# A change to a kernel

A Trainium2 kernel in raw Bass. Each change is traced through the code before it is run; then its result is given, and at the end why.

## The inputs

From the reference program:

~~~python
D_MODEL = 2048
BATCH = 1
SEQ = 256
DEPTH = 1
ATTN_WIDTH = D_MODEL // 2
HEAD_DIM = 64
N_Q_HEADS = ATTN_WIDTH // HEAD_DIM
N_KV_HEADS = 2
GROUP = N_Q_HEADS // N_KV_HEADS
KV_WIDTH = N_KV_HEADS * HEAD_DIM
WINDOW = 128
BLOCK = 128
RNN_WIDTH = D_MODEL - ATTN_WIDTH
RNN_HEAD_DIM = 128
N_RNN_HEADS = RNN_WIDTH // RNN_HEAD_DIM
CHUNK = 64
MIX_WIDTH = ATTN_WIDTH + RNN_WIDTH
D_FF = 4 * D_MODEL
IN_WIDTH = ATTN_WIDTH + 2 * KV_WIDTH + 4 * RNN_WIDTH
SPLITS = tuple(int(s) for s in np.cumsum([ATTN_WIDTH, KV_WIDTH, KV_WIDTH,
                                           RNN_WIDTH, RNN_WIDTH, RNN_WIDTH]))
EPS = 1e-6
DEPTH_2 = 2
MIX = D_MODEL
D_MLA = MIX // 2
D_CONV = MIX - D_MLA
N_HEADS = 8
NOPE_DIM = 128
ROPE_DIM = 64
V_DIM = D_MLA // N_HEADS
QK_DIM = NOPE_DIM + ROPE_DIM
Q_LORA = 512
KV_LORA = 256
ROPE_THETA = 10000.0
Q_BLOCK = 128
CONV_K = 31
IN_COLS = Q_LORA + KV_LORA + ROPE_DIM + D_MLA + 2 * D_CONV + D_CONV
_drawn_inputs = setup_inputs
def setup_inputs(seed=0):
    out = dict(first_inputs(seed))
    for name, value in second_inputs(seed + 1).items():
        if name != "x":
            out[name + "_2"] = value
    return out
def setup_inputs(seed=0):
    import zlib
    import numpy as np
    out = dict(_drawn_inputs(seed))
    spreads = {}
    factors = {'rnn_lb_logits': 8.0,
     'ada_b_2': 4.919,
     'norm_g_2': 3.803,
     'q_lat_g_2': 8.0,
     'kv_lat_g_2': 8.0,
     'q_norm_g_2': 8.0,
     'k_norm_g_2': 8.0,
     'glu_b_2': 8.0,
     'dw_b_2': 8.0,
     'conv_ln_g_2': 5.493,
     'conv_ln_b_2': 8.0,
     'b_pw_2': 8.0}
    for name, (base, spread) in spreads.items():
        noise = np.random.default_rng([zlib.crc32(name.encode()), seed]).standard_normal(out[name].shape)
        drawn = base * np.exp(spread * noise) if base else spread * noise
        out[name] = __import__('jax').numpy.asarray(drawn.astype(out[name].dtype))
    for name, factor in factors.items():
        out[name] = (out[name] * factor).astype(out[name].dtype)
    return out
~~~

## The kernel

This version passes the check below. Parts that the changes do not touch are left out, as marked.

~~~python
from contextlib import ExitStack
import numpy as np
import concourse.bass as bass
from concourse import mybir
F32 = mybir.dt.float32
F32R = mybir.dt.float32r
U32 = mybir.dt.uint32
I32 = mybir.dt.int32
ACT = mybir.ActivationFunctionType
ALU = mybir.AluOpType
AX = mybir.AxisListType
EPS = 1e-6
NRAW = 4
TAPS = (4, 3)
ADA_OUT = 8
NHL = 4
# ... lines 17 to 20 left out
    at, out = 0, {}
# ... lines 22 to 64 left out
        tt = np.array([b * 2 * m + m + i for b in range(64 // m) for i in range(m)])[None, :]
# ... lines 66 to 69 left out
    at, out = 0, {}
# ... lines 71 to 87 left out
    def __init__(self, e, signals):
        self.e, self.signals, self.passed = e, signals, {}
    def wait_ge(self, name, value):
        if self.passed.get(name, 0) < value:
            self.passed[name] = value
            self.e.wait_ge(self.signals[name], value)
class Course:
    def __init__(self, chunks, split, adaptive):
        self.chunks, self.split, self.adaptive = chunks, split, adaptive
        self.halves = [(i, k0, min(2, nk - k0), w, k0 + 2 >= nk) for i, (kind, _, nk, w, *_) in enumerate(chunks)
                       if kind == "w" for k0 in range(0, nk, 2)]
        self.strands, self.half, self.cut, self.opened = [], 0, 0, 0
        self.turn, self.held = 0, None
    def small_bank(self):
        self.turn += 1
        if 4 + self.turn % 4 == self.held:
            self.turn += 1
        return 4 + self.turn % 4
    def start(self, strand):
        self.strands.append(strand)
        return strand
    def beat(self, n=1):
        for strand in list(self.strands):
            for _ in range(n):
# ... lines 112 to 119 stand in the diff
            elif self.cut < self.half + NHL:
# ... lines 121 to 126 stand in the diff
        for j in range(n.first, n.first + n.count):
            _, _, nk, w, _ = self.halves[j]
            assert j == self.half and w == n.width and j < self.cut
# ... lines 130 to 136 stand in the diff
    def tap_steps(self, L, c0):
        yield range(4)
# ... lines 139 to 142 left out
            n, turn = n + k, turn + 1
    def drain(self, *strands):
# ... lines 145 to 153 stand in the diff
        for n in ("w_in2", "w_q_up", "w_kv_up", "w_pw", "w_out2"):
            sizes[f"{n}_{layer}"] = sizes[n]
    chunks, order = [], []
    adaptive = [(layer, third, k) for layer in range(2) for third in range(3) for k in range(16)]
    turn = 0
    def weights(tensor, which, k0=0, k1=None, pair=None):
        nonlocal turn
        kts, widths = sizes[tensor]
        for g in which:
            w = widths[g]
            order.append((tensor, g, k0, k1 or kts, kts, w, turn % 2 if pair is None else pair))
            turn += pair is None
            for k in range(k0, k1 or kts, 4):
                nk = min(4, kts - k)
                a = kts * 128 * sum(widths[:g]) + k * 128 * w
                chunks.append(("w", t[tensor][a:a + 128 * nk * w].rearrange("(p w) -> p w", p=128), nk, w))
    def spread(n, *parts):
        n0 = len(chunks)
        for tensor, which in parts:
            weights(tensor, which)
        fresh = chunks[n0:]
        del chunks[n0:]
        for q, c in enumerate(fresh):
            chunks.append(c)
            for _ in range((q + 1) * n // len(fresh) - q * n // len(fresh)):
                layer, third, k = adaptive.pop(0)
                at = 128 * (48 * layer + 16 * third + k)
# ... lines 181 to 189 stand in the diff
        weights(f"w_in2_{layer}", (5, 4))
        weights(f"w_q_up_{layer}", range(3))
        weights(f"w_in2_{layer}", (6, 7, 8, 9))
# ... lines 193 to 200 left out
    group, first, stored, taken, before = {}, 0, 0, 0, {}
    for tensor, g, k0, k1, kts, w, pair in order:
# ... lines 203 to 218 stand in the diff
    return chunks, group
# ... lines 220 to 226 stand in the diff
    "rope_v rope_t up_relu up_sq up_h up_l "
# ... lines 228 to 234 stand in the diff
    m = {}
    def sb(c, name, shape, dt=F32):
        m[name] = c.enter_context(nc.sbuf_tensor(name, shape, dt))
    sb(ctx, "X", [128, 2, 2048])
    sb(ctx, "HTh", [128, 16, 256], F32R)
    sb(ctx, "HTl", [128, 16, 256], F32R)
# ... lines 241 to 247 left out
    sb(ctx, "CN", [128, nconst])
    sb(ctx, "Y", [128, 2, 2048])
# ... lines 250 to 254 left out
    sb(ctx, "ST", [128, 64])
    sb(ctx, "MODC", [128, 2, 3, 16])
    for i in range(8):
        m[f"PS{i}"] = ctx.enter_context(nc.psum_tensor(f"PS{i}", [128, 512], F32))
    sb(ctx, "VT", [128, 4, 256])
# ... lines 260 to 281 left out
    with ExitStack() as c:
        sb(c, "GB1", [128, 2048])
        sb(c, "SJ", [128, 512])
# ... lines 285 to 290 stand in the diff
        sb(c, "KV", [128, 3, 256])
        with ExitStack() as d:
# ... lines 293 to 298 left out
                sb(f, "GT", [128, 2048])
                sb(f, "OH", [128, 8, 256], F32R)
                sb(f, "OL", [128, 8, 256], F32R)
# ... lines 302 to 316 left out
def views(m):
    col, place = columns()[0], constant_places()[0]
    def pk(name):
        a, n = col[name]
        return m["PK"][:, a:a + n]
    def cn(name):
        a, n = place[name]
        return m["CN"][:, a:a + n]
    return pk, cn
def bc_tok(v, n):
# ... lines 327 to 335 stand in the diff
    pe = Queue(e, signals)
    pk, cn = views(m)
    ident, ones = cn("ident"), cn("ones")
    bank = [m[f"PS{i}"] for i in range(8)]
    free = {}
    HTh, HTl, Y, VT = m["HTh"], m["HTl"], m["Y"], m["VT"]
# ... lines 342 to 345 left out
    course = Course(chunks, split, adaptive)
    def small():
        b = course.small_bank()
        if b in free:
            pe.wait_ge(*free[b])
# ... lines 351 to 356 stand in the diff
        if n.pair >= 2 and n.k0 == 0:
            for b in (2 * n.pair, 2 * n.pair + 1):
                pe.wait_ge(*free[b])
        bk = [bank[2 * n.pair], bank[2 * n.pair + 1]]
        kt = n.k0
        for j, nk in course.begin(n):
            wh, wl, w = m[f"WH{j % NHL}"], m[f"WL{j % NHL}"], n.width
            pe.wait_ge("split", j + 1)
            for kk in range(nk):
                pe.wait_ge(*ready(kt))
                first, final = kt == 0, kt == n.kts - 1
                ah, al = act_h(kt), act_l(kt)
                for i in range(cols or 0):
                    sh = wh[:, kk * w + 128 * i:kk * w + 128 * i + 128]
                    sl = wl[:, kk * w + 128 * i:kk * w + 128 * i + 128]
                    out = bk[i // 2][:, 256 * (i % 2):256 * (i % 2) + 256]
# ... lines 373 to 389 stand in the diff
            free[2 * n.pair] = free[2 * n.pair + 1] = n.taken
    def tile_of(name, first=0):
        return lambda kt: m[name][:, first + kt, :]
    hidden = tile_of("HTh"), tile_of("HTl")
    def turn(q):
# ... lines 395 to 407 stand in the diff
    def attention():
        QA, KA, VA, S, PT = m["QA"], m["KA"], m["VA"], m["S"], m["PT"]
# ... lines 410 to 448 left out
        free[b] = ("att_ms", 1)
# ... lines 450 to 487 left out
    def head_outputs():
        HS, SR = m["HS"], m["S"][:, :, 0:256]
# ... lines 490 to 525 left out
    def rope_tables():
        yield
        yield
# ... lines 529 to 551 left out
    def heads(L):
        QP, KV, HS, SQR = m["QP"], m["KV"], m["HS"], m["SQR"]
# ... lines 554 to 631 left out
        while any(strand in course.strands for strand in taps):
# ... lines 633 to 639 left out
        free[b] = ("n_mean", L + 1)
# ... lines 641 to 648 left out
        free[b] = ("n_ms", 2 * L + 1)
# ... lines 650 to 683 left out
    side_h = course.start(head_outputs())
    for g in range(2):
# ... lines 686 to 705 stand in the diff
            products(group[f"w_in2_{L}", g], *hidden, h, cols=4)
        taps = [course.start(convolution(L, 0))]
# ... lines 708 to 728 left out
        mla = tile_of("OH"), tile_of("OL"), lambda kt: ("o_l", 4 * L + kt // 2 + 1)
        for cg in range(2):
            products(group[f"w_out2_{L}", cg, "half"], *mla, rows=(0, 512))
        course.drain(side, norm)
# ... lines 733 to 743 stand in the diff
    pk, cn = views(m)
    ident = cn("ident")
    mask_words = cn("masks").bitcast(U32)
    bank = [m[f"PS{i}"] for i in range(8)]
    X, Y, ST, HTh, HTl, VT = m["X"], m["Y"], m["ST"], m["HTh"], m["HTl"], m["VT"]
    MODC, HS, MXB = m["MODC"], m["HS"], m["MXB"]
    col = columns()[0]
    def tt(name, out, a, b, op):
        return e.tensor_tensor(out, a, b, op).then_inc(signals[name], 1)
# ... lines 753 to 756 left out
    def adaptive(i):
# ... lines 758 to 762 left out
        e.scalar_tensor_tensor(raw[:, :], raw[:, :], 1.0, m["CB"][:, :], ALU.mult, ALU.mult,
                               accum_out=mod[:, k:k + 1]).then_inc(signals["ada"], 1)
        if k == 15:
            a = col[f"ada_b{layer}"][0] + 16 * third
            dve.wait_ge("pk", 16)
            dve.wait_ge("ada", n)
            tt("ada_col", mod, mod, m["PK"][:, a:a + 16], ALU.add)
# ... lines 770 to 797 stand in the diff
            if q < 2:
                dve.wait_ge("ht_h", 16 * q + kt + 1)
                e.scalar_tensor_tensor(HTl[:, kt, :], b[:, 0:256], gain[:, kt:kt + 1], HTh[:, kt, :].bitcast(F32),
                                       ALU.mult, ALU.subtract).then_inc(signals["ht_l"], 1)
            else:
                dve.wait_ge("ht_v", 16 * (q - 2) + kt + 1)
# ... lines 804 to 809 stand in the diff
        RB, OA = MXB, m["QA"]
# ... lines 811 to 983 left out
    def head_outputs():
        HS = m["HS"]
# ... lines 986 to 1019 left out
    def rope_tables():
        COS, SIN, KQ = m["COS"], m["SIN"], MXB
# ... lines 1022 to 1117 left out
    def heads(L):
        KV, HS, SQR, COS, SIN = m["KV"], m["HS"], m["SQR"], m["COS"], m["SIN"]
# ... lines 1120 to 1216 left out
    def channel_norm(L, taps):
        UG, MU, RV = m["UG"], m["R2"], MXB
        while any(strand in course.strands for strand in taps):
# ... lines 1220 to 1223 left out
        e.tensor_scalar(MU[:, :], b[:, 0:256], 1.0 / 1024, None, ALU.mult).then_inc(signals["n_mean"], 1)
# ... lines 1225 to 1232 left out
        e.tensor_scalar(RV[:, :], b[:, 0:256], 1.0 / 1024.0, EPS, ALU.mult, ALU.add).then_inc(signals["n_ms"], 1)
# ... lines 1234 to 1238 left out
        for f in range(0, 8, 2):
            dve.wait_ge("p_h", 8 * L + f // 2 + 1)
            tt("p_l", HTl[:, 8 + f:10 + f, :], UG[:, f:f + 2, :], HTh[:, 8 + f:10 + f, :].bitcast(F32), ALU.subtract)
            yield
    def gate_rows(L):
# ... lines 1244 to 1271 stand in the diff
    course.group(group["w_in", 0])
    side_a = course.start(attention())
# ... lines 1274 to 1290 left out
    for q, (first, src) in enumerate(((0, m["QA"]), (8, m["FR"]))):
        for i in (0, 4):
# ... lines 1293 to 1331 stand in the diff
            course.group(n)
            dve.wait_ge("half_done", n.done)
            dve.wait_ge("uz", L + 1)
            dve.wait_ge(*group[f"w_in2_{L}", g + 1].taken)
# ... lines 1336 to 1364 left out
        for cg in range(2):
# ... lines 1366 to 1368 left out
        for g in range(2):
# ... lines 1370 to 1378 left out
            op.then_inc(signals["taken"], 1)
            for i in range(4 * g, 4 * g + 4, 2):
                dve.wait_ge("p_h", 8 * L + 4 + i // 2 + 1)
# ... lines 1382 to 1397 stand in the diff
    pk, cn = views(m)
    bank = [m[f"PS{i}"] for i in range(8)]
    X, Y, ST, HTh, HTl, VT = m["X"], m["Y"], m["ST"], m["HTh"], m["HTl"], m["VT"]
    MODC, HS, MXB = m["MODC"], m["HS"], m["MXB"]
    def split(j, i, k0, nk, w, final):
        act.wait_ge(f"raw{i % NRAW}", 16 * (i // NRAW + 1))
        if j >= NHL:
            act.wait_ge("half_done", j - NHL + 1)
        e.activation(m[f"WH{j % NHL}"][:, 0:nk * w], m[f"RAW{i % NRAW}"][:, k0 * w:(k0 + nk) * w],
                     ACT.Copy).then_inc(signals["high"], 1)
    def adaptive(i):
        pass
    course = Course(chunks, split, adaptive)
# ... lines 1411 to 1422 stand in the diff
            gain = pk(("mix_pre", "mlp_pre")[q])
        else:
            act.wait_ge("gc", L + 1)
            act.wait_ge("ada_col", 3 * L + 2)
        for kt in range(16):
            b = small()
            act.wait_ge("turned", 16 * q + kt + 1)
            if q < 2:
                e.activation(HTh[:, kt, :], b[:, 0:256], ACT.Copy, scale=gain[:, kt:kt + 1]).then_inc(
                    signals["ht_h"], 1)
            else:
                e.activation(HTh[:, kt, :], b[:, 0:256], ACT.Identity, scale=ST[:, kt:kt + 1],
                             bias=MODC[:, L, 0, kt:kt + 1])
                if kt >= 4:
# ... lines 1437 to 1444 stand in the diff
        for g in range(2):
            while ("query", g) not in flags:
# ... lines 1447 to 1544 left out
    def head_outputs():
        HS, SR = m["HS"], m["S"][:, :, 0:256]
# ... lines 1547 to 1570 left out
    def rope_tables():
        act.wait_ge("att_out", 8)
        act.wait_ge("r_done", 2)
        e.dma_start(HS[:, :].bitcast(I32), t["positions"].broadcast_to([128, 256])).then_inc(signals["pos"], 16)
        yield
        yield
        act.wait_ge("rope_v", ROPE_STEPS)
        e.activation(m["COS"][:, :], m["COS"][:, :], ACT.Sin)
        e.activation(m["SIN"][:, :], m["SIN"][:, :], ACT.Sin).then_inc(signals["rope_t"], 2)
# ... lines 1580 to 1619 left out
    def heads(L):
        QP, KV, HS, SQR = m["QP"], m["KV"], m["HS"], m["SQR"]
# ... lines 1622 to 1687 left out
        while any(strand in course.strands for strand in taps):
# ... lines 1689 to 1723 left out
    def store_R(n, dst):
        act.wait_ge("half_done", n.done)
        for i in range(2):
            op = e.activation(dst(i), bank[2 * n.pair + i][:, :], ACT.Copy)
        op.then_inc(signals["stored"], 1)
    def store_biased(n, dst, func, bias):
        act.wait_ge("half_done", n.done)
        for f in range(4):
# ... lines 1732 to 1758 stand in the diff
    e.dma_start(m["SINK"][:, :], t["sinks"].broadcast_to([128, 16])).then_inc(signals["sink"], 16)
    QA, KA, VA, FR, QR = m["QA"], m["KA"], m["VA"], m["FR"], m["QR"]
# ... lines 1761 to 1796 left out
    for first, src, name, ready in ((0, QA, "att_out", (4, 8)), (8, FR, "r_done", (1, 2))):
        for i in (0, 4):
            act.wait_ge(name, ready[i // 4])
            e.activation(HTh[:, first + i:first + i + 4, :], src[:, i:i + 4, :], ACT.Copy).then_inc(
                signals["mix_h"], 1)
    act.wait_ge("mix_l", 4)
# ... lines 1803 to 1852 stand in the diff
            n = group[f"w_in2_{L}", g]
# ... lines 1854 to 1893 left out
        for cg in range(2):
            course.group(group[f"w_out2_{L}", cg, "half"])
        course.drain(side, norm)
        for g in range(2):
            course.group(group[f"w_pw_{L}", g])
            for i in range(4 * g, 4 * g + 4, 2):
# ... lines 1900 to 1912 stand in the diff
    nconst = constant_places()[1]
    halves, adaptive, emptied = 0, 0, []
    for kind, _, nk, *_ in chunks:
        if kind == "w":
            halves += (nk + 1) // 2
            emptied.append(("split", halves))
# ... lines 1919 to 1926 stand in the diff
        if i >= NRAW:
            sp.wait_ge(*emptied[i - NRAW])
        e.dma_start(m[f"RAW{i % NRAW}"][:, 0:nk * w], src).then_inc(signals[f"raw{i % NRAW}"], 16)
    for cg in range(4):
# ... lines 1931 to 1941 left out
        signals = {name: ctx.enter_context(nc.semaphore(name)) for name in SIGNALS}
# ... lines 1943 to 1967 left out
        cols = w[:, c:c + n] if order is None else w[:, order[c:c + n]]
# ... lines 1969 to 2003 left out
    pk = np.zeros((128, ncol), np.float32)
    def put(name, v):
        at, n = col[name]
# ... lines 2007 to 2045 left out
~~~

## The check

Each version is built for the chip and then run in the instruction-level simulator with its race detector on. The run must end, and the outputs must be finite and agree with the reference within bounds. A version can fail by a data race, a semaphore race, a deadlock, NaN or inf, wrong values, a read of memory that it has not written, or a refusal by the build. The simulator fills memory that was never written with NaN and refuses most reads of bytes that still belong to an earlier tile.

## Change 1, to the kernel above

~~~diff
--- before.py
+++ after.py
@@ -112,8 +112,8 @@
                 if next(strand, "end") == "end":
                     self.strands.remove(strand)
                     break
-    def cut_ahead(self):
-        while self.opened < len(self.chunks):
+    def cut_ahead(self, most=99):
+        while self.opened < len(self.chunks) and most:
             if self.chunks[self.opened][0] == "a":
                 self.adaptive(self.opened)
                 self.opened += 1
@@ -121,6 +121,7 @@
                 self.split(self.cut, *self.halves[self.cut])
                 self.opened += self.halves[self.cut][-1]
                 self.cut += 1
+                most -= 1
             else:
                 break
     def begin(self, n):
@@ -130,7 +131,8 @@
             yield j, nk
             self.half += 1
             self.beat()
-            self.cut_ahead()
+            if not (n.staggered and j >= n.done - 2):
+                self.cut_ahead()
     def group(self, n):
         for _ in self.begin(n):
             pass
@@ -145,9 +147,10 @@
         while any(s in self.strands for s in strands):
             self.beat()
 class Group:
-    def __init__(self, first, count, k0, kts, width, pair, taken, before):
+    def __init__(self, first, count, k0, kts, width, pair, taken, before, staggered):
         self.first, self.count, self.k0, self.kts, self.width = first, count, k0, kts, width
         self.pair, self.taken, self.before, self.done = pair, taken, before, first + count
+        self.staggered = staggered
 def weight_course(t):
     sizes = weight_groups()
     for layer in range(2):
@@ -181,9 +184,12 @@
                 chunks.append(("a", t["ada_w"][at:at + 128, :], 1, 2048, (layer, third, k)))
     weights("w_in", MIX_ORDER)
     weights("w_out", range(1))
-    spread(ADA_OUT, ("w_out", range(1, 4)))
-    spread(len(adaptive), ("w_up", range(8)), ("w_down", range(4)), ("w_up", range(8, 16)),
-           ("w_down", range(4, 8)))
+    spread(ADA_OUT, ("w_out", range(1, 3)))
+    weights("w_out", (3,))
+    weights("w_up", (0,))
+    spread(len(adaptive), ("w_up", range(1, 8)), ("w_down", range(4)), ("w_up", range(8, 16)),
+           ("w_down", range(4, 7)))
+    weights("w_down", (7,))
     for layer in range(2):
         weights(f"w_in2_{layer}", (1, 0, 3, 2))
         weights(f"w_kv_up_{layer}", range(4))
@@ -203,16 +209,22 @@
         count = (k1 - k0 + 1) // 2
         mark = None
         if k1 == kts:
-            if tensor[:4] == "w_pw" or tensor[:6] == "w_out2" or (tensor == "w_down" and g >= 4) or (
-                    tensor[:5] == "w_in2" and g in (0, 4)):
+            if tensor[:4] == "w_pw" or (tensor[:5] == "w_in2" and g in (0, 4)):
                 taken += 1
                 mark = ("taken", taken)
+            elif tensor[:6] == "w_out2":
+                mark = ("g_mul", 8 * int(tensor[7]) + 2 * g + 2)
+            elif tensor == "w_out":
+                mark = ("y_gain", 2 * g + 2)
+            elif tensor == "w_down" and g >= 4:
+                mark = ("y_sum", 2 * g - 6)
             elif tensor == "w_up":
                 mark = ("up_relu", 2 * g + 2)
             else:
                 stored += 1
                 mark = ("stored", stored)
-        n = Group(first, count, k0, kts, w, pair, mark, None if k0 else before.get(pair))
+        staggered = (tensor, g) in (("w_out", 3), ("w_down", 7)) or (tensor[:6] == "w_out2" and g == 3)
+        n = Group(first, count, k0, kts, w, pair, mark, None if k0 else before.get(pair), staggered)
         before[pair] = mark
         group[(tensor, g) if k1 == kts else (tensor, g, "half")] = n
         first += count
@@ -220,7 +232,7 @@
 SIGNALS = (
     "raw0 raw1 raw2 raw3 x0 x1 pk id cn c sink gain pos out "
     "high split half_done stored taken ada ada_col c_act "
-    "mean_sum mean root rstd xs turned ht_v ht_h ht_l x_sq x_up mix_h mix_l y_sq y_gain "
+    "warm mean_sum mean root rstd xs turned ht_v ht_h ht_l x_sq x_up x_wide x_row mix_h mix_l tile0 y_sum y_sq y_gain "
     "score score_in top top_neg soft_exp soft_sink soft_add probs pt_mm pt pv oa att_sq att_ss att_ms att_root att_out "
     "ones_row lb lb_sig r_sig r_f r_log r_key r_cum r_last r_att r_diag r_gap r_exp0 r_edge r_cross r_ax "
     "r_diff r_exp r_pair r_level r_head r_out r_sq r_ss r_ms r_root r_wide r_unit r_done "
@@ -228,7 +240,7 @@
     "gc uz taps0 taps1 l_sq l_ss l_rms l_root l_mul l_h l_l "
     "q_rope_sq h_sq h_sum h_rope_sum h_ms h_root h_gain h_rot h_sin h_rope h_wide h_apply "
     "a_score a_in a_top a_exp a_add a_probs a_tp a_pt a_pv a_out o_h o_l "
-    "n_sum n_mean n_sub n_sq n_ss n_ms n_root n_scale n_silu p_h p_l pw g_mm g_row x2"
+    "n_sum n_mean n_sub n_sq n_ss n_ms n_root n_scale n_silu p_h p_l pw g_mm g_row g_mul x2"
 ).split()
 def tiles(nc, ctx):
     ncol, nconst = columns()[1], constant_places()[1]
@@ -285,6 +297,7 @@
     with ExitStack() as c:
         sb(c, "Uh", [128, 32, 256], F32R)
         sb(c, "Ul", [128, 32, 256], F32R)
+        sb(c, "XR", [128, 256])
     with ExitStack() as c:
         sb(c, "UV", [128, 8, 286])
         sb(c, "UG", [128, 8, 256])
@@ -327,9 +340,9 @@
     return v.rearrange("p (o t) -> p o t", o=1).broadcast_to([128, n, 256])
 def flat(v):
     return v.rearrange("p a b -> p (a b)")
+X_LATE = ((), (), (1,), (2,), (3,), (4, 5), (6,), (7,))
 PARTS = (slice(0, 128), slice(128, 384))
-X_SQ = (2, 6, 10, 18)
-SQUARES = ((44, 1), (44, 2), (44, 2), (44, 4))
+TURNED_BY = ((2, 4, 6, 8), (5, 6, 7, 8), (3, 4, 6, 8), (5, 6, 7, 8))
 V4 = "p (h c t) -> p h c t"
 def tensor_program(e, m, signals, plan):
     chunks, group = plan
@@ -351,6 +364,40 @@
         return b
     def mm(b, c0, c1, lhs, rhs, st, sp, rows=slice(0, 128)):
         return e.matmul(bank[b][rows, c0:c1], lhs, rhs, start=st, stop=sp, skip_group_check=True)
+    def row_products(bk, cols, rows, tt, ah, al, wh, wl, at, first, final):
+        c, width = rows
+        sh, sl = ah[:, 128 * tt:128 * tt + 128], al[:, 128 * tt:128 * tt + 128]
+        mh, ml = wh[:, at + c:at + c + width], wl[:, at + c:at + c + width]
+        out = bk[1][:, width * tt:width * tt + width] if cols else bk[tt][:, 0:width]
+        st = first and not (cols and tt)
+        e.matmul(out, sh, mh, start=st, stop=False, skip_group_check=True)
+        e.matmul(out, sh, ml, start=False, stop=False, skip_group_check=True)
+        return e.matmul(out, sl, mh, start=False, stop=final, skip_group_check=True)
+    def staggered(n, act_h, act_l, ready):
+        if n.before:
+            pe.wait_ge(*n.before)
+        if n.pair >= 2:
+            for b in (2 * n.pair, 2 * n.pair + 1):
+                pe.wait_ge(*free[b])
+        bk = [bank[2 * n.pair], bank[2 * n.pair + 1]]
+        def tile(j, nk, tt):
+            for kk in range(nk):
+                kt = 2 * (j - n.first) + kk
+                op = row_products(bk, None, (0, n.width), tt, act_h(kt), act_l(kt), m[f"WH{j % NHL}"],
+                                  m[f"WL{j % NHL}"], kk * n.width, kt == 0, kt == n.kts - 1)
+            return op
+        for j, nk in course.begin(n):
+            pe.wait_ge("split", j + 1)
+            for kk in range(nk):
+                pe.wait_ge(*ready(2 * (j - n.first) + kk))
+            op = tile(j, nk, 0)
+            if j == n.done - 1:
+                op.then_inc(signals["tile0"], 1)
+            if j > n.first:
+                tile(j - 1, 2, 1).then_inc(signals["half_done"], 1)
+        tile(j, nk, 1).then_inc(signals["half_done"], 1)
+        if n.pair >= 2:
+            free[2 * n.pair] = free[2 * n.pair + 1] = n.taken
     def products(n, act_h, act_l, ready, cols=None, rows=None):
         if n.before:
             pe.wait_ge(*n.before)
@@ -373,17 +420,8 @@
                     e.matmul(out, sh, ah, start=first and i % 2 == 0, stop=False, skip_group_check=True)
                     e.matmul(out, sh, al, start=False, stop=False, skip_group_check=True)
                     op = e.matmul(out, sl, ah, start=False, stop=final, skip_group_check=True)
-                if rows:
-                    c, width = rows
-                    for tt in range(2):
-                        sh, sl = ah[:, 128 * tt:128 * tt + 128], al[:, 128 * tt:128 * tt + 128]
-                        mh = wh[:, kk * w + c:kk * w + c + width]
-                        ml = wl[:, kk * w + c:kk * w + c + width]
-                        out = bk[1][:, width * tt:width * tt + width] if cols else bk[tt][:, 0:width]
-                        st = first and not (cols and tt)
-                        e.matmul(out, sh, mh, start=st, stop=False, skip_group_check=True)
-                        e.matmul(out, sh, ml, start=False, stop=False, skip_group_check=True)
-                        op = e.matmul(out, sl, mh, start=False, stop=final, skip_group_check=True)
+                for tt in range(2) if rows else ():
+                    op = row_products(bk, cols, rows, tt, ah, al, wh, wl, kk * w, first, final)
                 kt += 1
             op.then_inc(signals["half_done"], 1)
         if n.pair >= 2:
@@ -395,13 +433,26 @@
         for kt in range(16):
             b = small()
             pe.wait_ge("id", 16)
-            pe.wait_ge("xs", 8 * q + 2 * (kt // 4) + 2)
+            if q == 1:
+                pe.wait_ge("x_up", TURNED_BY[q][kt // 4])
+            else:
+                pe.wait_ge("xs", 8 * (q - (q > 1)) + TURNED_BY[q][kt // 4])
             for tt in range(2):
-                op = e.transpose(bank[b][:, 128 * tt:128 * tt + 128], Y[:, tt, 128 * kt:128 * kt + 128], ident)
+                op = e.transpose(bank[b][:, 128 * tt:128 * tt + 128],
+                                 m["X" if q == 1 else "Y"][:, tt, 128 * kt:128 * kt + 128], ident)
             op.then_inc(signals["turned"], 1)
             free[b] = ("ht_l", 16 * q + kt + 1) if q < 2 else ("ht_v", 16 * (q - 2) + kt + 1)
             if kt % 2:
                 yield
+        if q == 1:
+            yield
+            b = small()
+            pe.wait_ge("rstd", 4)
+            for tt in range(2):
+                op = mm(b, 128 * tt, 128 * tt + 128, m["ST"][:, 54 + tt:55 + tt].broadcast_to([128, 128]), ident,
+                        tt == 0, tt == 1)
+            op.then_inc(signals["x_wide"], 1)
+            free[b] = ("x_row", 1)
     def h_ready(q):
         return lambda kt: ("ht_l", 16 * q + kt + 1)
     flags = set()
@@ -686,20 +737,26 @@
         products(group["w_in", 9 + g], *hidden, h, cols=4)
         flags.add(("late", g))
     course.drain(side_a, side_r, side_h)
-    for cg in range(4):
-        products(group["w_out", cg], *hidden, lambda kt: ("mix_l", kt // 4 + 1), rows=(0, 512))
+    mixed = lambda kt: ("mix_l", kt // 4 + 1)
+    for cg in range(3):
+        products(group["w_out", cg], *hidden, mixed, rows=(0, 512))
+    staggered(group["w_out", 3], *hidden, mixed)
     course.start(turn(1))
+    course.cut_ahead()
     course.beat(2)
-    course.start(rope_tables())
     h = h_ready(1)
     for half in range(2):
+        ready = lambda kt: ("up_l", 16 * half + kt // 2 + 1)
         for g in range(8):
             products(group["w_up", 8 * half + g], *hidden, h, cols=4)
-        for cg in range(4):
-            products(group["w_down", 4 * half + cg], tile_of("Uh"), tile_of("Ul"),
-                     lambda kt: ("up_l", 16 * half + kt // 2 + 1), rows=(0, 512))
+            if half == 0 and g == 0:
+                course.start(rope_tables())
+        for cg in range(3 if half else 4):
+            products(group["w_down", 4 * half + cg], tile_of("Uh"), tile_of("Ul"), ready, rows=(0, 512))
+    staggered(group["w_down", 7], tile_of("Uh"), tile_of("Ul"), ready)
     for L in range(2):
         course.start(turn(2 + L))
+        course.cut_ahead()
         course.beat(2)
         h = h_ready(2 + L)
         for g in (1, 0):
@@ -733,11 +790,12 @@
         for g in range(2):
             products(group[f"w_pw_{L}", g], tile_of("HTh", 8), tile_of("HTl", 8),
                      lambda kt: ("p_l", 8 * L + kt // 2 + 1), cols=4)
-        for cg in range(4):
-            products(group[f"w_out2_{L}", cg], lambda kt: m["OH"][:, kt, :] if kt < 8 else HTh[:, kt - 8, :],
-                     lambda kt: m["OL"][:, kt, :] if kt < 8 else HTl[:, kt - 8, :],
-                     lambda kt: ("o_l", 4 * L + kt // 2 + 1) if kt < 8 else ("p_l", 8 * L + kt // 2 + 1),
-                     rows=(0, 512))
+        both = (lambda kt: m["OH"][:, kt, :] if kt < 8 else HTh[:, kt - 8, :],
+                lambda kt: m["OL"][:, kt, :] if kt < 8 else HTl[:, kt - 8, :],
+                lambda kt: ("o_l", 4 * L + kt // 2 + 1) if kt < 8 else ("p_l", 8 * L + kt // 2 + 1))
+        for cg in range(3):
+            products(group[f"w_out2_{L}", cg], *both, rows=(0, 512))
+        staggered(group[f"w_out2_{L}", 3], *both)
 def vector_program(e, m, signals, plan):
     chunks, group = plan
     dve = Queue(e, signals)
@@ -770,28 +828,30 @@
     course = Course(chunks, split, adaptive)
     def small():
         return bank[course.small_bank()]
-    rows = [0, 0]
-    def row_rstd(slot, first, count, n, *before):
-        s = ST[:, slot:slot + 2]
+    rows = [0, 0, 0]
+    def mean_square(slot, width, first, count, n, *before):
+        s = ST[:, slot:slot + width]
         dve.wait_ge(*before)
-        src = ST[:, first:first + 2]
+        src = ST[:, first:first + width]
         if count > 1:
             rows[0] += 1
-            e.tensor_reduce(s, ST[:, first:first + 2 * count].rearrange("p (t c) -> p t c", t=2), AX.X,
+            e.tensor_reduce(s, ST[:, first:first + width * count].rearrange("p (t c) -> p t c", t=width), AX.X,
                             ALU.add).then_inc(signals["mean_sum"], 1)
             dve.wait_ge("mean_sum", rows[0])
             src = s
         rows[1] += 1
         e.tensor_scalar(s, src, 1.0 / n, EPS, ALU.mult, ALU.add).then_inc(signals["mean"], 1)
-        dve.wait_ge("root", rows[1])
+    def row_rstd(slot, width=1):
+        rows[2] += 1
+        s = ST[:, slot:slot + width]
+        dve.wait_ge("root", rows[2])
         e.reciprocal(s, s).then_inc(signals["rstd"], 1)
-        dve.wait_ge("rstd", rows[1])
+        dve.wait_ge("rstd", rows[2])
+    def scaled(t, *cs):
+        for c in cs:
+            e.tensor_scalar(Y[:, t, 512 * c:512 * c + 512], X[:, t, 512 * c:512 * c + 512], ST[:, 54 + t:55 + t], None,
+                            ALU.mult).then_inc(signals["xs"], 1)
     def turn(q):
-        row_rstd(54, *SQUARES[q], 2048.0, "x_sq", X_SQ[q])
-        for c in range(4):
-            for tt_ in range(2):
-                e.tensor_scalar(Y[:, tt_, 512 * c:512 * c + 512], X[:, tt_, 512 * c:512 * c + 512],
-                                ST[:, 54 + tt_:55 + tt_], None, ALU.mult).then_inc(signals["xs"], 1)
         gain = pk(("mix_pre", "mlp_pre")[q]) if q < 2 else None
         for kt in range(16):
             b = small()
@@ -804,6 +864,12 @@
                 tt("ht_l", HTl[:, kt, :], VT[:, kt % 4, :], HTh[:, kt, :].bitcast(F32), ALU.subtract)
             if kt % 2:
                 yield
+        if q == 1:
+            mean_square(54, 2, 44, 4, 2048.0, "x_sq", 10)
+            row_rstd(54, 2)
+            yield
+            wide.append(small())
+    wide = []
     flags = set()
     def attention():
         S, MX, SM = m["S"], m["MX"], m["SM"]
@@ -1244,28 +1310,48 @@
         for j in range(4):
             course.small_bank()
             yield
-    def rows_gained(n, cg, add, gain, at):
-        bk = [bank[2 * n.pair], bank[2 * n.pair + 1]]
+    def gates(L):
+        dve.wait_ge("ada_col", 3 * L + 2)
+        if L:
+            dve.wait_ge("ht_v", 16)
+        e.scalar_tensor_tensor(ST[:, 0:16], MODC[:, L, 1, :], 1.0, pk(f"norm_g{L}"), ALU.add, ALU.mult).then_inc(
+            signals["gc"], 1)
+    def sums(n, cg, i):
         cols = slice(512 * cg, 512 * cg + 512)
-        if add:
-            dve.wait_ge("half_done", n.done)
-            for i in range(2):
-                op = e.tensor_tensor(Y[:, i, cols], bk[i][:, :], Y[:, i, cols], ALU.add)
-            op.then_inc(signals["taken"], 1)
-        dve.wait_ge("gain", 16 * (2 + cg if add else 1))
-        for i in range(2):
-            dve.wait_ge("y_sq", 2 * at + i + 1)
-            tt("y_gain", Y[:, i, cols], Y[:, i, cols], gain, ALU.mult)
-    def finish_rows(r):
-        row_rstd(42, 32, 4, 2048.0, "y_sq", 8 * r + 8)
-        dve.wait_ge("y_gain", 8 * r + 8)
-        for tt_ in range(2):
-            for c in range(2):
-                x, y = X[:, tt_, 1024 * c:1024 * c + 1024], Y[:, tt_, 1024 * c:1024 * c + 1024]
-                e.scalar_tensor_tensor(x, y, ST[:, 42 + tt_:43 + tt_], x, ALU.mult, ALU.add).then_inc(
-                    signals["x_up"], 1)
+        tt("y_sum", Y[:, i, cols], bank[2 * n.pair + i][:, :], Y[:, i, cols], ALU.add)
+    def gained(r, n, cg, i):
+        cols = slice(512 * cg, 512 * cg + 512)
+        dve.wait_ge("gain", 16 * (2 + cg if r else 1))
+        dve.wait_ge("y_sq", 8 * r + 2 * cg + i + 1)
+        if r:
+            tt("y_gain", Y[:, i, cols], Y[:, i, cols], UR[1], ALU.mult)
+        else:
+            tt("y_gain", Y[:, i, cols], bank[2 * n.pair + i][:, :], m["GB1"][:, cols], ALU.mult)
+    def row_norm(r, n, i):
+        mean_square(42 + i, 1, 32 + 4 * i, 4, 2048.0, "y_sq", 8 * r + 6 + i + 1)
+        gained(r, n, 3, i)
+        row_rstd(42 + i)
+        dve.wait_ge("y_gain", 8 * r + 6 + i + 1)
+    def updated(i, *cs):
+        for c in cs:
+            x, y = X[:, i, 512 * c:512 * c + 512], Y[:, i, 512 * c:512 * c + 512]
+            e.scalar_tensor_tensor(x, y, ST[:, 42 + i:43 + i], x, ALU.mult, ALU.add).then_inc(signals["x_up"], 1)
+    UR = [flat(VT[:, 2 * i:2 * i + 2, :]) for i in range(2)]
+    e.memset(ST[:, 62:63], 1.0).then_inc(signals["warm"], 1)
+    dve.wait_ge("x0", 16)
+    e.scalar_tensor_tensor(Y[:, 0, :], X[:, 0, :], 1.0, X[:, 0, :], ALU.mult, ALU.mult,
+                           accum_out=ST[:, 44:45]).then_inc(signals["x_sq"], 1)
+    mean_square(54, 2, 44, 1, 2048.0, "x_sq", 2)
+    row_rstd(54, 2)
+    for c in range(2):
+        scaled(0, c)
+        scaled(1, c)
     course.start(turn(0))
+    course.cut_ahead(1)
     course.beat()
+    for c in range(2, 4):
+        scaled(0, c)
+        scaled(1, c)
     course.cut_ahead()
     course.beat()
     course.group(group["w_in", 2])
@@ -1293,39 +1379,76 @@
             at = slice(first + i, first + i + 4)
             dve.wait_ge("mix_h", 2 * q + i // 4 + 1)
             tt("mix_l", HTl[:, at, :], src[:, i:i + 4, :], HTh[:, at, :].bitcast(F32), ALU.subtract)
-    for cg in range(4):
-        course.group(group["w_out", cg])
-        rows_gained(group["w_out", cg], cg, False, m["GB1"][:, 512 * cg:512 * cg + 512], cg)
-    finish_rows(0)
+    for cg in range(3):
+        n = group["w_out", cg]
+        course.group(n)
+        for i in range(2):
+            gained(0, n, cg, i)
+    n = group["w_out", 3]
+    course.group(n)
+    for i in range(2):
+        row_norm(0, n, i)
+        updated(i, 0, 1, 2, 3)
     course.start(turn(1))
-    course.beat(2)
-    course.start(rope_tables())
-    UR = [flat(VT[:, 2 * i:2 * i + 2, :]) for i in range(2)]
+    course.beat()
+    course.cut_ahead(1)
+    course.beat()
+    course.cut_ahead()
     for half in range(2):
         for g in range(8):
-            course.group(group["w_up", 8 * half + g])
+            n = group["w_up", 8 * half + g]
+            course.group(n)
+            if half == 0 and g == 0:
+                course.start(rope_tables())
+                dve.wait_ge("x_wide", 1)
+                e.tensor_copy(m["XR"][:, :], wide[0][:, 0:256]).then_inc(signals["x_row"], 1)
+                dve.wait_ge("x_row", 1)
+            dve.wait_ge("half_done", n.done)
+            for i in range(2):
+                e.scalar_tensor_tensor(VT[:, 2 * i:2 * i + 2, :],
+                                       bank[2 * n.pair + i][:, :].rearrange("p (a b) -> p a b", a=2), 0.0,
+                                       bc_tok(m["XR"][:, :], 2), ALU.max, ALU.mult).then_inc(signals["up_relu"], 1)
             for i in range(2):
                 at = slice(4 * g + 2 * i, 4 * g + 2 * i + 2)
-                n = 16 * half + 2 * g + i + 1
-                dve.wait_ge("up_relu", n)
-                tt("up_sq", UR[i], UR[i], UR[i], ALU.mult)
-                dve.wait_ge("up_h", n)
+                dve.wait_ge("up_h", 16 * half + 2 * g + i + 1)
                 tt("up_l", flat(m["Ul"][:, at, :]), UR[i], flat(m["Uh"][:, at, :]).bitcast(F32), ALU.subtract)
         for cg in range(4):
             n = group["w_down", 4 * half + cg]
+            if half and cg == 3:
+                gates(0)
             course.group(n)
-            if half:
-                rows_gained(n, cg, True, UR[1], 4 + cg)
-    finish_rows(1)
+            for i in range(2) if half and cg < 3 else ():
+                if i == 0:
+                    dve.wait_ge("half_done", n.done)
+                    sums(n, cg, 0)
+                    sums(n, cg, 1)
+                gained(1, n, cg, i)
+    dve.wait_ge("tile0", 2)
+    sums(n, 3, 0)
+    row_norm(1, n, 0)
+    updated(0, 0)
+    dve.wait_ge("half_done", n.done)
+    sums(n, 3, 1)
+    updated(0, 1, 2, 3)
+    row_norm(1, n, 1)
+    updated(1, 0, 1)
+    mean_square(54, 1, 44, 4, 2048.0, "x_sq", 14)
+    updated(1, 2, 3)
+    row_rstd(54)
+    scaled(0, 0, 1)
+    mean_square(55, 1, 48, 4, 2048.0, "x_sq", 18)
+    row_rstd(55)
+    scaled(1, 0, 1)
+    for c in range(2, 4):
+        scaled(0, c)
+        scaled(1, c)
     for L in range(2):
-        dve.wait_ge("ada_col", 3 * L + 2)
-        if L:
-            dve.wait_ge("ht_v", 16)
-        e.scalar_tensor_tensor(ST[:, 0:16], MODC[:, L, 1, :], 1.0, pk(f"norm_g{L}"), ALU.add, ALU.mult).then_inc(
-            signals["gc"], 1)
         course.start(turn(2 + L))
-        course.beat(2)
-        dve.wait_ge("x_sq", X_SQ[2 + L])
+        course.beat()
+        course.cut_ahead(1)
+        course.beat()
+        course.cut_ahead()
+        dve.wait_ge("x_sq", 8 * L + 18)
         e.memset(m["UV"][:, :, 0:30], 0.0).then_inc(signals["uz"], 1)
         def glued(g, c0):
             n = group[f"w_in2_{L}", g]
@@ -1382,16 +1505,27 @@
                 tt("p_l", HTl[:, i:2 + i, :], CG[:, i:i + 2, :], HTh[:, i:2 + i, :].bitcast(F32), ALU.subtract)
         for cg in range(4):
             n = group[f"w_out2_{L}", cg]
+            cols = slice(512 * cg, 512 * cg + 512)
+            if cg == 3 and L == 0:
+                gates(1)
             course.group(n)
-            cols = slice(512 * cg, 512 * cg + 512)
-            dve.wait_ge("half_done", n.done)
             dve.wait_ge("g_row", 4 * L + 4)
             for i in range(2):
-                op = e.tensor_tensor(Y[:, i, cols], bank[2 * n.pair + i][:, :], m["GT"][:, cols], ALU.mult)
-            op.then_inc(signals["taken"], 1)
-            dve.wait_ge(*n.taken)
-            for i in range(2):
-                tt("x2", X[:, i, cols], X[:, i, cols], Y[:, i, cols], ALU.add)
+                if cg == 3 and i == 0:
+                    dve.wait_ge("tile0", 3 + L)
+                else:
+                    dve.wait_ge("half_done", n.done)
+                if cg < 3 and i:
+                    continue
+                for t in range(2) if cg < 3 else (i,):
+                    tt("g_mul", Y[:, t, cols], bank[2 * n.pair + t][:, :], m["GT"][:, cols], ALU.mult)
+                for t in range(2) if cg < 3 else (i,):
+                    dve.wait_ge("g_mul", 8 * L + 2 * cg + t + 1)
+                    tt("x2", X[:, t, cols], X[:, t, cols], Y[:, t, cols], ALU.add)
+                if cg == 3 and L == 0:
+                    mean_square(54 + i, 1, 44 + 4 * i, 4, 2048.0, "x_sq", 18 + 7 + i)
+                    row_rstd(54 + i)
+                    scaled(i, 0, 1, 2, 3)
 def scalar_program(e, m, signals, plan, t):
     chunks, group = plan
     act = Queue(e, signals)
@@ -1411,12 +1545,13 @@
     def small():
         return bank[course.small_bank()]
     rows = [0]
-    def row_root(slot):
+    def row_root(slot, width=1):
         rows[0] += 1
         act.wait_ge("mean", rows[0])
-        e.activation(ST[:, slot:slot + 2], ST[:, slot:slot + 2], ACT.Sqrt).then_inc(signals["root"], 1)
+        e.activation(ST[:, slot:slot + width], ST[:, slot:slot + width], ACT.Sqrt).then_inc(signals["root"], 1)
+    def root_table():
+        e.activation(ST[:, 63:64], ST[:, 62:63], ACT.Sqrt)
     def turn(q):
-        row_root(54)
         L = q - 2
         if q < 2:
             act.wait_ge("pk", 16)
@@ -1437,8 +1572,14 @@
                     act.wait_ge("ht_l", 16 * q + kt - 3)
                 e.activation(VT[:, kt % 4, :], b[:, 0:256], ACT.Identity, scale=ST[:, kt:kt + 1],
                              bias=MODC[:, L, 0, kt:kt + 1]).then_inc(signals["ht_v"], 1)
+            for at in X_LATE[kt // 2] if q == 1 and kt % 2 else ():
+                row_square(0, at // 4, at % 4)
             if kt % 2:
                 yield
+        if q == 1:
+            row_root(54, 2)
+            yield
+            course.small_bank()
     flags = set()
     def attention():
         S, MX, SM, PT, OA = m["S"], m["MX"], m["SM"], m["PT"], m["QA"]
@@ -1732,27 +1873,26 @@
             op = e.activation(dst(f), bank[2 * n.pair + f // 2][:, 256 * (f % 2):256 * (f % 2) + 256], func,
                               bias=bias[:, f:f + 1])
         op.then_inc(signals["stored"], 1)
-    def row_squares(n, cg, junk, at):
-        act.wait_ge(*n.taken)
-        for i in range(2):
-            if at or i:
-                act.wait_ge("y_sq", 2 * at + i)
-            e.activation(junk, Y[:, i, 512 * cg:512 * cg + 512], ACT.Square,
-                         accum_out=ST[:, 32 + 4 * i + cg:33 + 4 * i + cg]).then_inc(signals["y_sq"], 1)
-    def finish_rows(r):
-        row_root(42)
-        for tt in range(2):
-            for c in range(2):
-                act.wait_ge("x_up", 4 * r + 2 * tt + c + 1)
-                e.activation(Y[:, tt, 1024 * c:1024 * c + 1024], X[:, tt, 1024 * c:1024 * c + 1024], ACT.Square,
-                             accum_out=ST[:, 44 + 2 * tt + c:45 + 2 * tt + c]).then_inc(signals["x_sq"], 1)
+    def square_sum(src, junk, r, cg, i):
+        if r or cg or i:
+            act.wait_ge("y_sq", 8 * r + 2 * cg + i)
+        e.activation(junk, src, ACT.Square, accum_out=ST[:, 32 + 4 * i + cg:33 + 4 * i + cg]).then_inc(
+            signals["y_sq"], 1)
+    def row_square(r, i, c):
+        at = slice(512 * c, 512 * c + 512)
+        act.wait_ge("x_up", 8 * r + 4 * i + c + 1)
+        e.activation(Y[:, i, at], X[:, i, at], ACT.Square,
+                     accum_out=ST[:, 44 + 4 * i + c:45 + 4 * i + c]).then_inc(signals["x_sq"], 1)
+    e.dma_start(X[:, 1, :], t["x"][0, 128:256, :]).then_inc(signals["x1"], 16)
+    e.dma_start(m["CN"][:, 0:128], t["cn"][:, 0:128]).then_inc(signals["id"], 16)
     e.dma_start(m["PK"][:, :], t["pk"]).then_inc(signals["pk"], 16)
-    e.dma_start(m["CN"][:, 0:128], t["cn"][:, 0:128]).then_inc(signals["id"], 16)
-    for tt in range(2):
-        act.wait_ge(f"x{tt}", 16)
-        e.activation(Y[:, tt, :], X[:, tt, :], ACT.Square, accum_out=ST[:, 44 + tt:45 + tt]).then_inc(
-            signals["x_sq"], 1)
+    act.wait_ge("warm", 1)
+    root_table()
+    act.wait_ge("x1", 16)
+    e.activation(Y[:, 1, :], X[:, 1, :], ACT.Square, accum_out=ST[:, 45:46]).then_inc(signals["x_sq"], 1)
+    row_root(54, 2)
     course.start(turn(0))
+    course.cut_ahead(1)
     course.beat()
     course.cut_ahead()
     course.beat()
@@ -1803,50 +1943,81 @@
     e.dma_start(m["GB1"][:, :], t["mix_post"].broadcast_to([128, 2048])).then_inc(signals["gain"], 16)
     for cg in range(4):
         n = group["w_out", cg]
+        if cg == 3:
+            root_table()
         course.group(n)
-        store_R(n, lambda i: Y[:, i, 512 * cg:512 * cg + 512])
-        row_squares(n, cg, m["SJ"][:, :], cg)
+        for i in range(2):
+            if cg == 3 and i == 0:
+                act.wait_ge("tile0", 1)
+            else:
+                act.wait_ge("half_done", n.done)
+            square_sum(bank[2 * n.pair + i][:, :], m["SJ"][:, :], 0, cg, i)
+            if cg == 3:
+                row_root(42 + i)
         if cg == 0:
             act.wait_ge("c", 16)
             e.activation(m["CB"][:, :], m["CB"][:, :], ACT.Silu).then_inc(signals["c_act"], 1)
-    finish_rows(0)
+    row_square(0, 0, 0)
     course.start(turn(1))
-    course.beat(2)
-    course.start(rope_tables())
+    course.beat()
+    course.cut_ahead(1)
+    course.beat()
+    course.cut_ahead()
     UR = [flat(VT[:, 2 * i:2 * i + 2, :]) for i in range(2)]
     for half in range(2):
         for g in range(8):
             n = group["w_up", 8 * half + g]
             course.group(n)
-            act.wait_ge("half_done", n.done)
+            if half == 0 and g == 0:
+                course.start(rope_tables())
             for i in range(2):
                 at = slice(4 * g + 2 * i, 4 * g + 2 * i + 2)
                 k = 16 * half + 2 * g + i
-                if k >= 2:
-                    act.wait_ge("up_l", k - 1)
-                e.activation(UR[i], bank[2 * n.pair + i][:, :], ACT.Relu).then_inc(signals["up_relu"], 1)
+                act.wait_ge("up_relu", k + 1)
+                e.activation(UR[i], UR[i], ACT.Square).then_inc(signals["up_sq"], 1)
                 act.wait_ge("up_sq", k + 1)
                 if half:
                     act.wait_ge("half_done", group["w_down", 3].done)
                 e.activation(flat(m["Uh"][:, at, :]), UR[i], ACT.Copy).then_inc(signals["up_h"], 1)
         for cg in range(4):
             n = group["w_down", 4 * half + cg]
+            cols = slice(512 * cg, 512 * cg + 512)
             if half:
                 act.wait_ge("up_l", 32)
                 act.wait_ge("y_gain", 8 + 2 * cg)
-                e.dma_start(UR[1], t["mlp_post"][:, 512 * cg:512 * cg + 512].broadcast_to([128, 512])).then_inc(
-                    signals["gain"], 16)
+                e.dma_start(UR[1], t["mlp_post"][:, cols].broadcast_to([128, 512])).then_inc(signals["gain"], 16)
+                if cg == 3:
+                    root_table()
                 course.group(n)
-                row_squares(n, cg, UR[0], 4 + cg)
+                for i in range(2) if cg < 3 else ():
+                    act.wait_ge("y_sum", 2 * cg + i + 1)
+                    square_sum(Y[:, i, cols], UR[0], 1, cg, i)
             else:
                 course.group(n)
-                store_R(n, lambda i: Y[:, i, 512 * cg:512 * cg + 512])
-    finish_rows(1)
+                store_R(n, lambda i: Y[:, i, cols])
+    act.wait_ge("y_sum", 7)
+    square_sum(Y[:, 0, cols], UR[0], 1, 3, 0)
+    row_root(42)
+    row_square(1, 0, 0)
+    act.wait_ge("y_sum", 8)
+    square_sum(Y[:, 1, cols], UR[0], 1, 3, 1)
+    row_root(43)
+    for c in range(1, 4):
+        row_square(1, 0, c)
+    row_square(1, 1, 0)
+    row_square(1, 1, 1)
+    row_root(54)
+    row_square(1, 1, 2)
+    row_square(1, 1, 3)
+    row_root(55)
     CG = Y[:, 1, :].rearrange("p (h t) -> p h t", h=8)
     MG = Y[:, 0, :].rearrange("p (h t) -> p h t", h=8)
     for L in range(2):
         course.start(turn(2 + L))
-        course.beat(2)
+        course.beat()
+        course.cut_ahead(1)
+        course.beat()
+        course.cut_ahead()
         UV, UG, QN, QP, KN, KV, V2 = (m[k] for k in ("UV", "UG", "QN", "QP", "KN", "KV", "V2"))
         glu = pk(f"glu_b{L}")
         def conv_gate(g, f0):
@@ -1900,13 +2071,16 @@
                 act.wait_ge(*group[f"w_pw_{L}", g].taken)
                 e.activation(HTh[:, i:2 + i, :], CG[:, i:i + 2, :], ACT.Copy).then_inc(signals["p_h"], 1)
         for cg in range(4):
+            if cg == 3 and L == 0:
+                root_table()
             course.group(group[f"w_out2_{L}", cg])
-            if L == 0:
-                cols = slice(512 * cg, 512 * cg + 512)
-                for i in range(2):
-                    act.wait_ge("x2", 2 * cg + i + 1)
-                    e.activation(Y[:, i, cols], X[:, i, cols], ACT.Square,
-                                 accum_out=ST[:, 44 + 4 * i + cg:45 + 4 * i + cg]).then_inc(signals["x_sq"], 1)
+            cols = slice(512 * cg, 512 * cg + 512)
+            for i in range(2) if L == 0 else ():
+                act.wait_ge("x2", 2 * cg + i + 1)
+                e.activation(Y[:, i, cols], X[:, i, cols], ACT.Square,
+                             accum_out=ST[:, 44 + 4 * i + cg:45 + 4 * i + cg]).then_inc(signals["x_sq"], 1)
+                if cg == 3:
+                    row_root(54 + i)
 def sync_program(e, m, signals, plan, t):
     chunks, group = plan
     sp = Queue(e, signals)
@@ -1919,8 +2093,7 @@
         else:
             adaptive += 1
             emptied.append(("ada", adaptive))
-    for tt in range(2):
-        e.dma_start(m["X"][:, tt, :], t["x"][0, 128 * tt:128 * tt + 128, :]).then_inc(signals[f"x{tt}"], 16)
+    e.dma_start(m["X"][:, 0, :], t["x"][0, 0:128, :]).then_inc(signals["x0"], 16)
     for i, (_, src, nk, w, *_) in enumerate(chunks):
         if i == NRAW:
             e.dma_start(m["CN"][:, 128:nconst], t["cn"][:, 128:nconst]).then_inc(signals["cn"], 16)
~~~

### Trace

1. The hunks in order.
- `cut_ahead(most)`: bounded number of cuts. `begin` skips cutting in the last two halves of a staggered group.
- `Group.staggered`.
- Chunk order: `w_out` 3, `w_up` 0 and `w_down` 7 carry no adaptive chunks.
- Marks: `y_gain`, `y_sum` and `g_mul` replace some `stored`/`taken`.
- Signals: `warm x_wide x_row tile0 y_sum g_mul`.
- `XR` [128,256] after `Uh`/`Ul`. Tables `X_LATE`, `TURNED_BY`.
- PE: `row_products`, `staggered`, `turn(1)` on raw X, two broadcast matmuls, rope start moved.
- DVE: first square, `mean_square`/`row_rstd` separated, `gates`, `sums`, `gained`, relu times `XR`, layer tail by tile.
- ACT: squares from PSUM, Square in place on VT, `X_LATE` squares, `root_table`, x1 DMA.
- SP: only x0.

2. Staggered slots. Can `WH[(j-1)%4]` be overwritten before `tile(j - 1, 2, 1)`? Split j+3 takes that slot and ACT waits `half_done` j. Count j is posted by exactly that tile. Trip j=first posts nothing, and the last trip posts two in all, so the total is n.count. The last cut comes after j=done-3 and reaches cut=done+2, leaving two splits. `cut_ahead(1)` and `cut_ahead()` make these up after the group, and PE calls `cut_ahead()` too, so `assert j < self.cut` holds.

3. Banks under staggering. `tile0` fires after the last write to bk[0]; the matmuls that follow write only bk[1]. TensorE completes matmuls in order (the Trainium skill's TensorE page), so a reader of bank 2*pair is clear of PE. `tile0` goes 1, 2, 3, 4 for w_out 3, w_down 7 and the two w_out2 groups; the waits are 1, 2, 3+L. For w_out, ACT squares the bank, then DVE `gained` waits `y_sq` 2cg+i+1 before reading the same bank. `y_gain` 2g+2 therefore covers both readers.

4. Other marks. `y_sum` at g=4 is 2 and at g=7 is 8; DVE issues 1..8. `g_mul` uses `tensor[7]`, the layer digit of `w_out2_0`; DVE posts 8L+2cg+t+1. `up_relu` 2g+2 is now posted by DVE, the only reader of those banks. No mark is out of step.

5. Does the earlier adaptive chunk lock? With 8 chunks and n=8, the first adaptive chunk follows w_out 1's first chunk. DVE meets it after j=5 of w_out 0 and may block on the activated CB. DVE has by then split halves 0..9, so PE finishes all 8 of w_out 0. ACT needs only raw chunks and `half_done` up to 8; the chunk at +6 needs slot +2, already emptied. ACT reaches Silu and DVE resumes. Closed, as far as the omitted wait in `adaptive` shows.

6. First norm. DVE increments `x_sq` once and ACT once; the only wait is 2, which needs both. The next ACT increment waits `x_up`, posted by DVE after that. DVE reads X[:,1] after ACT waited x1, through `x_sq`. `warm` precedes the read of ST[:,62].

7. `turn(1)`. PE tile kt waits `x_up` 5, 6, 7, 8. `updated(0,...)` gives 1-4 and `updated(1,c)` 5+c, so both rows of each column block are present. X_LATE after kt=5, 7, 9, 11, 13, 15 gives squares 1, 2, 3, 4-5, 6, 7, plus `row_square(0,0,0)`: eight, so `x_sq` = 10 as waited. Beats: two before w_up 0 and eight inside it. Beat 9 holds the mean and root, beat 10 the `small()`, on all three engines, so bank turns agree. `rstd` is 1 first, 2 and 3 from the row norms, 4 here, and PE waits 4.

8. Is the broadcast right? lhsT is ST[:,54+tt] repeated, rhs ident: out[m,n]=rstd[n]. The first has start and clears the bank's bits; the second without start overwrites columns 128-255. DVE copies 0:256 after `x_wide` and waits `x_row`. Then relu(v)*rstd squared equals the square of relu(rstd*v). Only one PSUM input enters the scalar_tensor_tensor, which is legal.

9. VT hazards. DVE rewrites UR[i] for g+1 after waiting `up_h` for both i of g, and ACT's Square and Copy precede it. Square in place is followed by a wait on `up_sq`. The gain DMA into UR[1] waits `up_l` 32 and `y_gain` 8+2cg; the last gives 14, before `gain` 80. The junk UR[0] is protected by `y_sq`.

10. MLP tail. The `y_sq` wait is 15 for i=0 and 16 for i=1; ACT posts in that order. `x_up` runs 9, 10-12, 13-14, 15-16, matching row_square. ACT's roots 5..8 match means 42, 43, 54, 55. Mean 54 waits `x_sq` 14 (squares 11..14 are row 0) and mean 55 waits 18. ACT's root for 54 follows `x_up` 14, which DVE gives before that mean: no cycle. `scaled` overwrites Y only after those squares.

11. TURNED_BY. For q=2, `xs` goes 9,10 (row 0), 11,12 (row 1), then pairs: thresholds 11, 12, 14, 16 fit. For q=3, row 0 gives 17-20 and row 1 21-24: 21..24 fit. Row means wait `x_sq` 25 and 26, the last square of each row.

12. `gates`. gates(0) runs before w_down 7's group, when every adaptive chunk is behind DVE's cut. gates(1) waits `ht_v` 16, so ACT has finished with ST[:,0:16]. The rope start sits after w_up 0 on all engines, and its DVE/ACT coupling keeps the same beat spacing.

13. Memory. XR is 1024 bytes. It overlays sibling-scope bytes whose readers finished before w_up, and DVE writes it before its first read. The full total, and where COS/SIN lie, cannot be formed from printed lines. ST[:,62:64] has unseen neighbours as well.

14. Weighing. No count or order fails in the printed lines. The riskiest new access is the bank 2*pair read while PE still fills the other bank; the `tile0` increment after `tile(j, nk, 0)` closes it. The remainder is space or aliasing of XR in omitted lines, and the two-engine `x_sq`. The forecast is a pass.

Verdict before the run: it passes the check (chance of passing: 77 in 100).

### Result

The version passed the check. It also gave the right result on a Trainium2 chip.

## Why change 1 passed

A near version deadlocked:

~~~text
DeadlockException: Deadlock detected!
simulate(): machine quiescent with 18 timeline(s) still parked — deadlock:
  Core 0: DVE waits for PE, PE waits for DVE.
  Core 0: DVE is stuck at I-14884 (TensorCopy, kernel.py:1404): x_wide (Sem134) is 0 and must be >= 1. PE I-3178 (Matmult, kernel.py:366) would add 1, but comes 1 instruction after I-3177, where PE is stuck.
  Core 0: PE is stuck at I-3177 (Matmult, kernel.py:366): rstd (Sem126) is 4 and must be >= 5. DVE I-15746 (Reciprocal, kernel.py:848) would add 1, but comes 444 instructions after I-14884, where DVE is stuck; 5 more instructions would add to it.
  Core 0: PL is stuck at I-21440 (EventSemaphore): barrier_Pool_Activati
~~~

From that version to this one:

~~~diff
--- before.py
+++ after.py
@@ -448,5 +448,5 @@
             yield
             b = small()
-            pe.wait_ge("rstd", 5)
+            pe.wait_ge("rstd", 4)
             for tt in range(2):
                 op = mm(b, 128 * tt, 128 * tt + 128, m["ST"][:, 54 + tt:55 + tt].broadcast_to([128, 128]), ident,
~~~

The near version breaks the new handshake for the wide scale row. PE waits `pe.wait_ge("rstd", 4)`, then `mm` reads `ST[:, 54 + tt:55 + tt]` and posts `x_wide`. DVE must pass `dve.wait_ge("x_wide", 1)` before it copies into `XR`.

In the code, `row_rstd` has posted once before `turn(0)`, twice from `row_norm(0, n, i)`, and once in `turn(1)` as `row_rstd(54, 2)`. That fourth reciprocal writes both columns, so 4 is exactly the value PE needs. The next writer of that slot is the later `mean_square(54, 1, ...)`, behind the `x_wide` wait.

The near version waits for 5. The fifth reciprocal belongs to `row_norm(1, n, 0)`, after the copy. The message shows this cycle: DVE is stuck at I-14884 with `x_wide` 0. PE is stuck at I-3177 with `rstd` 4, and I-15746 comes 444 instructions after the copy. Its "5 more instructions" match the code: one more row norm, slots 54 and 55, and two in layer 0.

The deciding rule is in the code and the message: an engine must not wait for an increment that its partner issues only after the partner's own wait on something the first engine posts later.

The trace in hindsight. The forecast was right. Step 7 decided it: "`rstd` is 1 first, 2 and 3 from the row norms, 4 here, and PE waits 4", which is the count the near run confirms. It also placed the mean and root at beat 9 and the `small()` at beat 10. Step 14 ranked the `tile0` bank read as riskiest; the near run tests the `rstd` wait instead. Step 13 guessed that XR "overlays sibling-scope bytes"; step 5 rested on the omitted wait in `adaptive`. The pass settles the space doubt and shows no fault from XR or `ST[:,62:64]` in that run; the chip run gave the right result too.

To carry over. When a reciprocal or similar step is split out and one engine gains a wait on its running count, number every increment in program order. Check that the awaited one is issued before the producer blocks on the waiter.
